# A change to a kernel

A Trainium2 kernel in raw Bass. Each change is traced through the code before it is run; then its result is given, and at the end why.

## The inputs

From the reference program:

~~~python
D_MODEL = 1024
BATCH = 1
SEQ = 256
DEPTH = 2
CHUNK = 64
Q_BLOCK = 128
RMS_EPS = 1e-6
ROPE_THETA = 10000.0
NEG_INF = -1e30
A_HEADS = 16
A_KV_HEADS = 2
A_GROUP = A_HEADS // A_KV_HEADS
A_HEAD_DIM = 64
A_WINDOW = 128
A_WIN_CHUNKS = A_WINDOW // CHUNK
B_HEADS = 8
B_Q_LORA = 384
B_KV_LORA = 256
B_NOPE = 64
B_ROPE = 32
B_V = 64
B_QK = B_NOPE + B_ROPE
D_FF = 4 * D_MODEL
IN_SPLITS = (A_HEADS * A_HEAD_DIM, A_KV_HEADS * A_HEAD_DIM, A_KV_HEADS * A_HEAD_DIM,
             B_Q_LORA, B_KV_LORA + B_ROPE, D_MODEL, D_MODEL)
IN_COLS = sum(IN_SPLITS)
IN_OFFSETS = tuple(int(v) for v in np.cumsum(IN_SPLITS)[:-1])
kernel_name = "hybrid_swa_sink_mla_gated_encoder"
_drawn_inputs = setup_inputs
def setup_inputs(seed: int = 0) -> dict:
    key = jax.random.key(seed)
    ks = jax.random.split(key, 24)
    def w(k, shape, fan_in):
        return jax.random.normal(k, shape, jnp.float32) * fan_in ** -0.5
    def gain(k, n):
        return 1.0 + 0.05 * jax.random.normal(k, (DEPTH, n), jnp.float32)
    x = jax.random.normal(ks[0], (BATCH, SEQ, D_MODEL), jnp.float32)
    positions = jnp.broadcast_to(jnp.arange(SEQ, dtype=jnp.int32)[None, :], (BATCH, SEQ))
    return {
        "x": x,
        "positions": positions,
        "g_mix_pre": gain(ks[1], D_MODEL),
        "g_mix_post": gain(ks[2], D_MODEL),
        "g_mlp_pre": gain(ks[3], D_MODEL),
        "g_mlp_post": gain(ks[4], D_MODEL),
        "w_in": w(ks[5], (DEPTH, D_MODEL, IN_COLS), D_MODEL),
        "b_gate": 0.1 * jax.random.normal(ks[6], (DEPTH, 2, D_MODEL), jnp.float32),
        "sinks": 0.5 * jax.random.normal(ks[7], (DEPTH, A_HEADS), jnp.float32),
        "q_norm": gain(ks[8], B_Q_LORA),
        "kv_norm": gain(ks[9], B_KV_LORA),
        "w_uq": w(ks[10], (DEPTH, B_Q_LORA, B_HEADS * B_QK), B_Q_LORA),
        "w_ukv": w(ks[11], (DEPTH, B_KV_LORA, B_HEADS * (B_NOPE + B_V)), B_KV_LORA),
        "w_oa": w(ks[12], (DEPTH, A_HEADS * A_HEAD_DIM, D_MODEL), A_HEADS * A_HEAD_DIM),
        "w_ob": w(ks[13], (DEPTH, B_HEADS * B_V, D_MODEL), B_HEADS * B_V),
        "w_out": w(ks[14], (DEPTH, D_MODEL, D_MODEL), D_MODEL),
        "w_mlp_in": w(ks[15], (DEPTH, D_MODEL, D_FF), D_MODEL),
        "w_mlp_out": w(ks[16], (DEPTH, D_FF, D_MODEL), D_FF),
    }
def setup_inputs(seed=0):
    import zlib
    import numpy as np
    out = dict(_drawn_inputs(seed))
    spreads = {}
    factors = {'sinks': 8.0}
    for name, (base, spread) in spreads.items():
        noise = np.random.default_rng([zlib.crc32(name.encode()), seed]).standard_normal(out[name].shape)
        drawn = base * np.exp(spread * noise) if base else spread * noise
        out[name] = __import__('jax').numpy.asarray(drawn.astype(out[name].dtype))
    for name, factor in factors.items():
        out[name] = (out[name] * factor).astype(out[name].dtype)
    return out
~~~

## The kernel

This version passes the check below. Parts that the changes do not touch are left out, as marked.

~~~python
from contextlib import ExitStack
import concourse.bass as bass
import numpy as np
from concourse import mybir
F32 = mybir.dt.float32
F32R = mybir.dt.float32r
I32 = mybir.dt.int32
BF16 = mybir.dt.bfloat16
ALU = mybir.AluOpType
ACT = mybir.ActivationFunctionType
AX = mybir.AxisListType.X
P = 128
D = 1024
SEQ = 256
DEPTH = 2
CHUNK = 64
TT = SEQ // P
KD = D // P
EPS = 1e-6
THETA = 10000.0
NEG = -1e30
AH, AKV, AD = 16, 2, 64
AG = AH // AKV
BH, BQL, BKL, BN, BR, BV = 8, 384, 256, 64, 32, 64
BQK = BN + BR
# ... lines 26 to 31 stand in the diff
SCALE_A = AD ** -0.5
SCALE_B = BQK ** -0.5
NCHUNK = SEQ // CHUNK
BK = BQK + NCHUNK
NPAIR = AG // 2
NGAIN = KD + KD + KQ + KV
# ... lines 38 to 44 stand in the diff
NL = len(LOADS)
NP = 2 * NL
RAW = 4
RING = 4
MJ = DFF // COL
L_MLP = 32
L_LOOP = L_MLP + 6
# ... lines 52 to 59 stand in the diff
    return (0, cut) if p % 2 == 0 else (cut, nk)
QUANTA = ([("A", 1, 0, 0, NPAIR), ("A", 0, 0, 0, 8), ("A", 1, 1, NPAIR, NPAIR)]
          + [("A", c, g, NPAIR * g, NPAIR) for g in range(AKV) for c in (2, 3)]
          + [("B", 0, 0, h, 4) for h in (0, 4)] + [("B", 1, 0, h, 2) for h in (0, 2, 4, 6)])
NQ = len(QUANTA)
NA = sum(q[0] == "A" for q in QUANTA)
CONST_STEPS = 10
NROUND = 10
P_STEP = 28
# ... lines 69 to 72 left out
def fill_order():
    out = [("x", t, h) for t in range(TT) for h in range(2)]
    out += [("cq", 0), ("cq", 1), ("angles",), ("ckv",), ("kA",), ("kpe",), ("qpe",)]
# ... lines 76 to 81 left out
FILLS = fill_order()
NF = len(FILLS)
FILL = {name: i for i, name in enumerate(FILLS)}
HI_KINDS = ("x", "cq", "ckv", "mix", "xm", "h")
HI_FILL = {name: i for i, name in enumerate(f for f in FILLS if f[0] in HI_KINDS)}
# ... lines 87 to 93 stand in the diff
SUM_PARTS = [(n, h) for n in SUMS for h in range(2 if n[0] in ("mixpost", "mlppost") else 1)]
NPART = len(SUM_PARTS)
WIDTH = {"x": D, "cq": BQL, "ckv": BKL, "mixpost": D, "xm": D, "mlppost": D}
class Pos:
    def __init__(self, l, j=None):
        self.l, self.j = l, j
    def count(self, per_layer, n, per_j=0):
        value = self.l * per_layer + n
        return value if self.j is None else value + self.j * per_j
class Steps:
    def __init__(self, eng, sem, per_layer=0, per_j=0):
        self.eng, self.sem, self.per_layer, self.per_j, self.n, self.pos = eng, sem, per_layer, per_j, 0, None
# ... lines 106 to 109 left out
def build(nc, x_d, pos_d, g_mix_pre, g_mix_post, g_mlp_pre, g_mlp_post, w_in, b_gate, sinks_d, q_norm,
          kv_norm, w_uq, w_ukv, w_oa, w_ob, w_out, w_mlp_in, w_mlp_out, out_d):
    ctx = ExitStack()
    with ctx:
        def sb(name, shape, dt=F32):
            return ctx.enter_context(nc.sbuf_tensor(name, shape, dt))
        def sem(name):
            return ctx.enter_context(nc.semaphore(name))
        raw = sb("raw", [P, RAW, 4 * COL])
        w_hi = sb("w_hi", [P, RING, 2 * COL], F32R)
        w_lo = sb("w_lo", [P, RING, 2 * COL], F32R)
        s1_both = sb("s1_both", [P, 2, KD, SEQ], F32R)
        s1_hi, s1_lo = s1_both[:, 0], s1_both[:, 1]
        s2_hi = sb("s2_hi", [P, KD, SEQ], F32R)
        s2_lo = sb("s2_lo", [P, KD, SEQ], F32R)
# ... lines 125 to 131 left out
        latent = sb("latent", [P, TT, BQL + BKL + BR])
        k_a = tok[:, 1, COL:D].rearrange("p (t g c) -> p t g c", t=TT, g=AKV)
# ... lines 134 to 139 left out
        qT_b = sb("qT_b", [BK, BH, SEQ])
# ... lines 141 to 159 left out
        gain_rows, gain_rest = post_g[0:DEPTH * KD, 0, 0:P], post_g[0:DEPTH * (NGAIN - KD), 1, 0:P]
# ... lines 161 to 170 left out
        acc = [ctx.enter_context(nc.psum_tensor(f"acc{i}", [P, COL], F32)) for i in range(4)]
        sc = [ctx.enter_context(nc.psum_tensor(f"sc{i}", [P, COL], F32)) for i in range(2)]
        tp = [ctx.enter_context(nc.psum_tensor(f"tp{i}", [P, COL], F32)) for i in range(2)]
        raw_full = [sem(f"raw_full{i}") for i in range(RAW)]
        hi_ready = sem("hi_ready")
        lo_ready = sem("lo_ready")
        piece_used = sem("piece_used")
# ... lines 178 to 181 left out
        x_loaded = [sem(f"x_loaded{t}") for t in range(TT)]
        x_ready = [sem(f"x_ready{t}") for t in range(TT)]
        sums_ready = sem("sums_ready")
        rstd_ready = sem("rstd_ready")
        latent_out = sem("latent_out")
        proj_out = sem("proj_out")
        q_multiplied = sem("q_multiplied")
        angle_rows = sem("angle_rows")
        pool_roped = sem("pool_roped")
# ... lines 191 to 212 left out
        first_loaded = sem("first_loaded")
# ... lines 214 to 216 left out
        rest_loaded = sem("rest_loaded")
# ... lines 218 to 237 left out
        def raw_view(p):
            n, N = p // 2, LOADS[p // 2][2]
            k0, k1 = piece_rows(p)
# ... lines 241 to 247 left out
        def split_view(buf, p):
            k0, k1 = piece_rows(p)
# ... lines 250 to 274 left out
        h_banks = sc + tp
        def q_col(i):
            kind, t, g, h, n = QUANTA[i]
            return t * AKV * NPAIR + h if kind == "A" else TT * AH + t * BH + h
# ... lines 279 to 289 left out
            steps.link(eng.tensor_tensor(tmp, q[:, :, ::-1, :], sn, ALU.mult))
            steps.link(eng.tensor_tensor(q, q, cs, ALU.mult))
            return eng.tensor_tensor(q, q, tmp, ALU.add)
        block = ctx.enter_context(nc.Block())
        @block.sync
# ... lines 295 to 304 stand in the diff
            def load(pos, n, src, wait=True):
                _, nk, N = LOADS[n]
                if wait:
                    raw_free(pos, n)
                sp.dma_start(raw[:, n % RAW, 0:nk * N].rearrange("p (k n) -> p k n", k=nk),
                             src.rearrange("(k p) n -> p k n", p=P)).then_inc(raw_full[n % RAW], 16)
            for l in range(DEPTH):
# ... lines 312 to 318 stand in the diff
                            raw_free(pos, n)
                            for k in range(KQ):
                                sp.dma_start(raw[:, n % RAW, k * BH * (d1 - d0):(k + 1) * BH * (d1 - d0)]
                                             .rearrange("p (h d) -> p h d", h=BH),
                                             heads[:, k, :, d0:d1]).then_inc(raw_full[n % RAW], 16)
                            n += 1
                    for h in range(2):
# ... lines 326 to 339 stand in the diff
                    n += 1
                sp.dma_start(bias_g[:, :], b_gate[l].rearrange("a d -> (a d)").partition_broadcast(P))\
                    .then_inc(bias_loaded, 16)
                for c in range(4):
                    if c == 3:
                        for i, src in enumerate((g_mix_post, g_mlp_post)):
                            sp.dma_start(post_g[:, i, :], src[l].partition_broadcast(P)).then_inc(post_loaded, 16)
                    for h in range(2):
                        load(pos, n, w[h * COL:(h + 1) * COL, C_GATE + c * COL:C_GATE + (c + 1) * COL])
                        n += 1
                for src, h, c in ((w_oa, 0, 0), (w_oa, 1, 0), (w_oa, 0, 1), (w_ob, 0, 0), (w_oa, 1, 1), (w_ob, 0, 1),
                                  (w_out, 0, 0), (w_out, 0, 1), (w_out, 1, 0), (w_out, 1, 1)):
                    load(pos, n, src[l][h * COL:(h + 1) * COL, c * COL:(c + 1) * COL])
                    n += 1
                assert n == L_MLP
                def mlp_in(pos, n, j):
                    for h in range(2):
                        load(pos, n + h, w_mlp_in[l][h * COL:(h + 1) * COL, bass.ts(j, COL)])
                def mlp_out(pos, n, j):
                    for c in range(2):
                        load(pos, n + c, w_mlp_out[l][bass.ts(j, COL), c * COL:(c + 1) * COL])
# ... lines 361 to 363 left out
                with sp.Fori(0, LOOP_J) as j:
# ... lines 365 to 372 left out
            for t in range(TT):
                for c in range(2):
                    sp.wait_ge(x_ready[t], 4 * DEPTH + c + 1)
                    cols = slice(c * COL, (c + 1) * COL)
                    sp.dma_start(out_d[0, t * P:(t + 1) * P, cols], x[:, t, cols]).then_inc(stored[2 * t + c], 16)
            for done in stored:
                sp.wait_ge(done, 16)
        @block.gpsimd
        def _(pool):
# ... lines 382 to 402 left out
            def to_rstd(pos, name):
                c = SUMS[name]
                v = var[:, c:c + 1]
                pool.wait_ge(sums_ready, pos.count(NPART, SUM_PARTS.index((name, 0)) + 1))
                steps.link(g.tensor_tensor(v, sums[:, 0, c:c + 1], norm_k[:, 0], ALU.add))
                if (name, 1) in SUM_PARTS:
                    pool.wait_ge(sums_ready, pos.count(NPART, SUM_PARTS.index((name, 1)) + 1))
                    steps.link(g.tensor_tensor(v, v, sums[:, 1, c:c + 1], ALU.add))
                g.tensor_tensor(rstd[:, c:c + 1], v, norm_k[:, 1], ALU.pow).then_inc(rstd_ready, 1)
            def pool_rope(q, heads, half, t, stride):
                return rope(g, steps, gate_a[:, 1, 0:COL], q, heads, half, t, stride)
# ... lines 414 to 447 left out
            for l in range(DEPTH):
# ... lines 449 to 452 left out
                    to_rstd(pos, ("x", t))
                if l == 0:
                    pool.wait_ge(rstd_ready, TT)
                    chunk_rows(qT_b[BQK:BK, :, :], 0, 0, 1.0, 0.0)
                    chunk_rows(kT_b[BQK:BK, :, :], 1 - NCHUNK, 0, 0.0, NEG)
# ... lines 458 to 464 stand in the diff
                        c = SUMS[(name, t)]
# ... lines 466 to 473 stand in the diff
                    scale = rstd[:, SUMS[("x", t)]:SUMS[("x", t)] + 1].unsqueeze(2).to_broadcast([P, 4, AD // 2])
                    for a, table in enumerate((cost[:, t, :], sint[:, t, 1, :])):
                        ins = g.tensor_tensor(scaled_cs[:, a, t], table.unsqueeze(1).to_broadcast([P, 4, AD // 2]), scale,
# ... lines 477 to 493 stand in the diff
                    pool_rope(qb, BH, BR // 2, t, 2).then_inc(pool_roped, 1)
                    pool.wait_ge(pool_roped, pos.count(6, 2 * POOL_ROPED["qB"] + t + 1))
                pool.wait_ge(bank_done(("kpe",)), bank_turn(pos, ("kpe",)))
                g.tensor_copy(kT_b[BN:BQK, 1:BH, :], kT_b[BN:BQK, 0:1, :].to_broadcast([BR, BH - 1, SEQ]))\
# ... lines 498 to 507 left out
                pool.wait_ge(rstd_ready, pos.count(NSUM, c + 2))
# ... lines 509 to 520 left out
        def _(act):
# ... lines 522 to 530 left out
                s.activation(turns[:, :, :], ang[:, :, :], ACT.Sin, scale=0.5).then_inc(sines, 1)
                act.wait_ge(sines, 2)
                s.activation(neg_m[:, 0:1], turns[:, 0, 0:1], ACT.Exp)
            def hi(pos, upto):
                while state[0] <= upto:
# ... lines 536 to 542 stand in the diff
                    act.wait_ge(piece_used, pos.count(NP, p + 1, 8))
                    src, high = in_order(p, raw_view(p), split_view(w_hi, p))
                    s.copy(high, src).then_inc(hi_ready, 1)
                    state[0] += 1
            def turned_hi(pos, name):
                act.wait_ge(tp_full, pos.count(NF, FILL[name] + 1))
                b, kind = bank(name), name[0]
                if kind == "ckv":
                    for t in range(TT):
                        for k in range(KV):
                            i = 2 * t + k
                            ins = s.activation(s2_hi[:, KQ + k, t * P:(t + 1) * P], b[:, i * P:(i + 1) * P], ACT.Copy,
# ... lines 555 to 557 left out
                h, _, k0, nk, t = stationary(name)
                dst = h[:, k0:k0 + nk, t * P:(t + 1) * P]
                src = b[:, 0:nk * P].rearrange("p (k n) -> p k n", k=nk)
                col = {"x": G_PRE + k0, "xm": G_MLP + k0, "cq": G_QN}.get(kind)
                if col is None:
                    s.activation(dst, src, ACT.Copy, scale=0.5 if kind == "mix" else 1.0).then_inc(tp_hi, 1)
                    return
                for k in range(nk):
                    ins = s.activation(dst[:, k, :], src[:, k, :], ACT.Copy, scale=gain[:, col + k:col + k + 1])
                ins.then_inc(tp_hi, 1)
            def turned_copy(pos, name):
# ... lines 569 to 572 left out
                elif name[0] == "kA":
# ... lines 574 to 583 left out
            def nope_copy(dst, h0, src):
                for odd in range(2):
                    ins = s.copy(dst[0:BN, h0 + odd:h0 + 4:2, :],
                                 src[odd * BN:(odd + 1) * BN, :].rearrange("p (h n) -> p h n", h=2))
                ins.then_inc(proj_out, 1)
            def y_high(pos, yi):
                act.wait_ge(pv_done, pos.count(NQ, YLAST[yi] + 1))
                h, _, k0, nk, t = stationary(("y", yi))
                s.copy(h[:, k0:k0 + nk, t * P:(t + 1) * P], acc[2 + yi % 2][:, :].rearrange("p (k n) -> p k n", k=nk))\
                    .then_inc(y_hi, 1)
            def sum_squares(name, part, src):
                c = SUMS[name]
                scale = rstd2_mean[:, name[1]:name[1] + 1] if name[0] == "mlppost" else WIDTH[name[0]] ** -0.5
                return s.activation(squares[:, name[1], part * COL:part * COL + src.free_size()], src, ACT.Square,
                                    scale=scale, accum_out=sums[:, part, c:c + 1])
            def sum_x(pos, name, at):
                act.wait_ge(x_loaded[name[1]], 16)
                act.wait_ge(x_ready[name[1]], pos.count(4, at))
                sum_squares(name, 0, x[:, name[1], :]).then_inc(sums_ready, 1)
            def rs(name):
                c = SUMS[name]
                return rstd[:, c:c + 1]
            def wait_rstd(pos, name):
                act.wait_ge(rstd_ready, pos.count(NSUM, SUMS[name] + 1))
            def used(pos, p, per_j=8):
                act.wait_ge(piece_used, pos.count(NP, RING + p + 1, per_j))
            def post_sums(pos, name, p, between=None):
                t = name[1]
                for c in range(2):
# ... lines 613 to 616 left out
                    sum_squares(name, c, acc[2 * c + t][:, :]).then_inc(sums_ready, 1)
# ... lines 618 to 629 left out
            def h_hi_of(pos, j, k0, p):
                if p is not None:
                    used(pos, p)
                for b in range(2):
                    act.wait_ge(h_ready, pos.count(TT * MJ, TT * j + b + 1, TT))
                    s.copy(s2_hi[:, k0 + 2 * b:k0 + 2 * b + 2, :], bank_of_h(tok, b)).then_inc(h_hi, 1)
            def exps(pos, i):
# ... lines 637 to 642 left out
                for a in range(n):
                    ins = s.activation(probs[:, i % 2, a * w:(a + 1) * w], sc[i % 2][:, a * w:(a + 1) * w],
# ... lines 645 to 648 left out
            for l in range(DEPTH):
                pos = Pos(l)
                if l == 0:
                    act.wait_ge(gains_now, 1)
                    turned_hi(pos, ("x", 0, 0))
                    hi(pos, 1)
                turned_hi(pos, ("x", 0, 1))
                hi(pos, 3)
# ... lines 657 to 659 left out
                    sum_x(pos, ("x", t), 2)
                hi(pos, 6)
                for t in range(TT):
                    act.wait_ge(latent_out, pos.count(2 * TT, t + 1))
                    sum_squares(("cq", t), 0, latent[:, t, 0:BQL]).then_inc(sums_ready, 1)
# ... lines 665 to 678 stand in the diff
                        s.activation(v_ends[early, 1], v[late], ACT.Copy, scale=rs(("x", t))[late])
                        for half, rows in enumerate((early, late)):
# ... lines 681 to 691 stand in the diff
                hi(pos, 20)
                used(pos, 17)
                for t in range(TT):
                    s.copy(gate_b[:, t, 0:BH * BR], sc[0][:, t * BH * BR:(t + 1) * BH * BR]).then_inc(proj_out, 1)
# ... lines 696 to 702 stand in the diff
                hi(pos, 25)
                turned_copy(pos, ("qpe",))
                hi(pos, 26)
                for c, p in ((0, 25), (1, 27)):
                    hi(pos, p + 3 - c)
                    used(pos, p)
                    nope_copy(kT_b, 4 * c, acc[2 * c])
                    for t in range(TT):
                        ins = s.copy(v_b[:, t, 4 * c * BV:4 * (c + 1) * BV], acc[2 * c + 1][:, t * 4 * BV:(t + 1) * 4 * BV])
                    ins.then_inc(proj_out, 1)
                for r in range(NROUND):
                    for i in (2 * r - 1, 2 * r):
# ... lines 715 to 720 left out
                        if i % 2 == 1:
# ... lines 722 to 724 left out
                            hi(pos, P_STEP + 3 + 2 * r)
# ... lines 726 to 794 left out
        def _(dve):
            v = nc.vector
            steps = Steps(dve, vec_step)
            dve.sem_inc(lo_ready, 2 * RAW)
            for done in tp_done:
                dve.sem_inc(done, 1)
# ... lines 801 to 805 left out
            v.tensor_copy(gain[:, 0:KD], gain_all[:, 0, 0:KD]).then_inc(gains_now, 1)
            made = Steps(dve, angle_step)
            def take_rest():
                dve.wait_ge(rest_turned, 1)
                for c, n in GAINS[1:]:
                    ins = v.tensor_copy(gain_all[:, 0:DEPTH, c:c + n],
                                        sc[1][:, DEPTH * (c - KD):DEPTH * (c - KD + n)]
                                        .rearrange("p (l k) -> p l k", l=DEPTH))
                made.link(ins)
                v.tensor_copy(gain[:, KD:NGAIN], gain_all[:, 0, KD:NGAIN]).then_inc(rest_now, 1)
# ... lines 816 to 834 left out
            def lo(pos, upto):
                while state[0] <= upto:
                    p = state[0]
                    dve.wait_ge(hi_ready, pos.count(NP, p + 1, 8))
                    src, high, low = in_order(p, raw_view(p), split_view(w_hi, p).bitcast(F32), split_view(w_lo, p))
                    v.tensor_tensor(low, src, high, ALU.subtract).then_inc(lo_ready, 1)
                    state[0] += 1
            def turned_lo(pos, name):
# ... lines 843 to 854 left out
                h, low, k0, nk, t = stationary(name)
                dst = low[:, k0:k0 + nk, t * P:(t + 1) * P]
                hiv = h[:, k0:k0 + nk, t * P:(t + 1) * P].bitcast(F32)
                src = b[:, 0:nk * P].rearrange("p (k n) -> p k n", k=nk)
                col = {"x": G_PRE + k0, "xm": G_MLP + k0, "cq": G_QN}.get(kind)
                if kind == "mix":
                    v.scalar_tensor_tensor(out=dst, in0=src, scalar=0.5, in1=hiv, op0=ALU.mult,
                                           op1=ALU.subtract).then_inc(bank_done(name), 1)
                elif col is None:
                    v.tensor_tensor(dst, src, hiv, ALU.subtract).then_inc(bank_done(name), 1)
                else:
                    for k in range(nk):
                        ins = v.scalar_tensor_tensor(out=dst[:, k, :], in0=src[:, k, :],
# ... lines 868 to 870 left out
            def h_lo_of(pos, j, k0):
                for b in range(2):
                    dve.wait_ge(h_hi, pos.count(TT * (MJ - 1), TT * (j - 1) + b + 1, TT))
                    kk = slice(k0 + 2 * b, k0 + 2 * b + 2)
# ... lines 875 to 884 left out
                    ins.then_inc(h_summed, 1)
            def turned_copy(pos, name):
                dve.wait_ge(tp_full, pos.count(NF, FILL[name] + 1))
                i = name[1]
                if i >= 2:
# ... lines 890 to 896 stand in the diff
                        to = slice((a + odd) % 2 * AD, ((a + odd) % 2 + 1) * AD)
                        table = turned_cs[rows, a].rearrange("p (c q) -> p c q", c=NCHUNK).unsqueeze(1)\
                            .to_broadcast([AD, 2, NCHUNK, CHUNK])
                        ins = v.tensor_tensor(qT_a[to, c, :, odd, u].rearrange("p c (x q) -> p x c q", x=2), src[rows], table,
                                              ALU.mult)
                ins.then_inc(q_multiplied, 1)
# ... lines 903 to 912 left out
            def y_low(pos, yi):
                dve.wait_ge(y_hi, pos.count(NY, yi + 1))
                h, low, k0, nk, t = stationary(("y", yi))
                v.tensor_tensor(low[:, k0:k0 + nk, t * P:(t + 1) * P], acc[2 + yi % 2][:, :].rearrange("p (k n) -> p k n", k=nk),
                                h[:, k0:k0 + nk, t * P:(t + 1) * P].bitcast(F32), ALU.subtract).then_inc(y_out, 1)
            def used(pos, p):
                dve.wait_ge(piece_used, pos.count(NP, RING + p + 1))
            def rs(name):
                c = SUMS[name]
                return rstd[:, c:c + 1]
            def wait_rstd(pos, name):
                dve.wait_ge(rstd_ready, pos.count(NSUM, SUMS[name] + 1))
# ... lines 925 to 937 left out
            def gate_logits(pos, c):
                used(pos, P_STEP + 4 * c + 3)
                if c == 0:
                    dve.wait_ge(pool_roped, pos.count(6, 6))
# ... lines 942 to 959 left out
            def update_x(pos, name, which, between=None, before=None):
                t = name[1]
                for c in range(2):
                    if c == 1 and before is not None:
                        before()
                    dve.wait_ge(sums_ready, pos.count(NPART, SUM_PARTS.index((name, c)) + 1))
                    src, dst, gain_row = acc[2 * c + t][:, :], probs[:, c, :], post_g[:, which, c * COL:(c + 1) * COL]
                    if name[0] == "mlppost":
                        ins = v.scalar_tensor_tensor(out=dst, in0=src, scalar=rstd2[:, t:t + 1], in1=gain_row,
                                                     op0=ALU.mult, op1=ALU.mult)
                    else:
                        ins = v.tensor_tensor(dst, src, gain_row, ALU.mult)
# ... lines 972 to 975 left out
                for c in range(2):
                    cols = slice(c * COL, (c + 1) * COL)
                    v.scalar_tensor_tensor(out=x[:, t, cols], in0=probs[:, c, :], scalar=rs(name), in1=x[:, t, cols],
# ... lines 979 to 982 left out
            for l in range(DEPTH):
# ... lines 984 to 986 left out
                if l == 0:
                    dve.wait_ge(gains_now, 1)
                    take_angles()
                    lo(pos, 1)
                    turned(pos, ("x", 0, 0))
                    turned(pos, ("x", 0, 1))
# ... lines 993 to 1009 stand in the diff
                lo(pos, 18)
                dve.wait_ge(sinks_loaded, pos.count(16, 16))
                for x_ in range(2):
                    rows = slice(x_ * CHUNK, (x_ + 1) * CHUNK)
                    v.tensor_scalar(neg_sink[rows, :].rearrange("p (u o) -> p u o", o=2),
                                    sink_in[rows, :].rearrange("p (u x o) -> p u x o", x=2, o=2)[:, :, x_], -1.0, None, ALU.mult)
                turned(pos, ("ckv",))
                lo(pos, 20)
# ... lines 1018 to 1020 left out
                lo(pos, 22)
                multiply_q(pos, 0, 1)
                lo(pos, 26)
                used(pos, 23)
                multiply_q(pos, 1, 0)
                lo(pos, 28)
                multiply_q(pos, 1, 1)
                lo(pos, 30)
# ... lines 1029 to 1109 left out
        def _(pe):
# ... lines 1111 to 1115 left out
            nc.tensor.transpose(sc[0][:, 0:n], gain_rows[:, :], ident[0:n, 0:n]).then_inc(gains_turned, 1)
# ... lines 1117 to 1119 left out
            def turn_rest():
                pe.wait_ge(rest_loaded, 16 * (len(GAINS) - 1))
                n = DEPTH * (NGAIN - KD)
                nc.tensor.transpose(sc[1][:, 0:n], gain_rest[:, :], ident[0:n, 0:n]).then_inc(rest_turned, 1)
            def turn(pos, name, blocks):
                b = bank(name)
                pe.wait_ge(bank_done(name), pos.count(NF // 2, FILL[name] // 2 + 1))
                for i, src in reversed(list(enumerate(blocks))):
                    rows = src.free_size()
                    ins = nc.tensor.transpose(b[0:rows, i * P:(i + 1) * P], src, ident[:, :])
                ins.then_inc(tp_full, 1)
            def turned(pos, name):
                pe.wait_ge(bank_done(name), bank_turn(pos, name))
            def product(pos, p, k0, stat, banks, start=False, stop=False, tiles=(0, 1), release=True, mark=None,
                        free=None, between=None):
                a, b = piece_rows(p)
                N = LOADS[p // 2][2]
                h, low = stat
                pe.wait_ge(lo_ready, pos.count(NP, 2 * RAW + p + 1, 8))
                wh = split_view(w_hi, p).rearrange("p (k n) -> p k n", k=b - a)
                wl = split_view(w_lo, p).rearrange("p (k n) -> p k n", k=b - a)
                for t in tiles:
                    if free is not None:
                        free(t)
                    tk = slice(t * P, (t + 1) * P)
                    for k in range(b - a):
                        kk = k0 + a + k
                        if k == 0 and between is not None:
                            between()
                        mm(banks[t][:, 0:N], h[:, kk, tk], wh[:, k, :], start=(start and k == 0), stop=False)
                        mm(banks[t][:, 0:N], h[:, kk, tk], wl[:, k, :], start=False, stop=False)
                        ins = mm(banks[t][:, 0:N], low[:, kk, tk], wh[:, k, :], start=False,
                                 stop=(stop and k == b - a - 1))
                if release:
                    ins.then_inc(piece_used, 1)
                elif mark is not None:
                    ins.then_inc(mark, 1)
            s1, s2, yb = (s1_hi, s1_lo), (s2_hi, s2_lo), (yb_hi, yb_lo)
            def turn_x(pos, kind, t, halves=(0, 1)):
                for h in halves:
                    pe.wait_ge(x_half if t == 0 and h == 0 else x_loaded[t], 16)
                    pe.wait_ge(x_ready[t], pos.count(4, (2 if kind == "xm" else 0) + h + 1))
                    turn(pos, (kind, t, h), [x[:, t, (4 * h + k) * P:(4 * h + k + 1) * P] for k in range(4)])
            def first_product(pos, p0, kind, turned0=False):
                N = LOADS[p0 // 2][2]
                def part(t, xs, ws, pieces, first=False, last=False, release=False):
                    for i in pieces:
                        w = split_view(ws, p0 + i).rearrange("p (k n) -> p k n", k=2)
                        if ws is w_lo:
                            pe.wait_ge(lo_ready, pos.count(NP, 2 * RAW + p0 + i + 1))
# ... lines 1170 to 1200 left out
            def turned_product(pos, p, banks, free=None, between=None):
                for i in range(4):
                    if i == 2 and between is not None:
                        between()
                    pe.wait_ge(lo_ready, pos.count(NP, 2 * RAW + p + i + 1, 8))
                    wh, wl = (split_view(w, p + i).rearrange("p (k n) -> p k n", k=2) for w in (w_hi, w_lo))
                    for f in range(4):
                        if i == 0 and f % 2 == 0 and free is not None:
                            free(f // 2)
                        out, cols = banks[f // 2][:, (f % 2) * SEQ:(f % 2 + 1) * SEQ], slice(f * P, (f + 1) * P)
                        for k in range(2):
                            kk = 2 * i + k
                            mm(out, wh[:, k, cols], s1_hi[:, kk, :], start=(i == 0 and k == 0 and f % 2 == 0), stop=False)
                            mm(out, wh[:, k, cols], s1_lo[:, kk, :], start=False, stop=False)
                            ins = mm(out, wl[:, k, cols], s1_hi[:, kk, :], start=False, stop=(i == 3 and k == 1 and f % 2 == 1))
                    ins.then_inc(piece_used, 1)
            def turned_piece(pos, p, stat, k0, banks, block, first, last, free=None, release=True):
                h, low = stat
                a, b = piece_rows(p)
                pe.wait_ge(lo_ready, pos.count(NP, 2 * RAW + p + 1))
                wh, wl = (split_view(w, p).rearrange("p (k n) -> p k n", k=b - a) for w in (w_hi, w_lo))
                for f in range(2 * len(banks)):
                    if first and f % 2 == 0 and free is not None:
                        free(f // 2)
                    out = banks[f // 2][:, (f % 2) * SEQ:(f % 2 + 1) * SEQ]
                    for k in range(b - a):
                        kk = k0 + a + k
                        mm(out, block(wh, k, f), h[:, kk, :], start=(first and k == 0 and f % 2 == 0), stop=False)
                        mm(out, block(wh, k, f), low[:, kk, :], start=False, stop=False)
                        ins = mm(out, block(wl, k, f), h[:, kk, :], start=False, stop=(last and k == b - a - 1 and f % 2 == 1))
                if release:
                    ins.then_inc(piece_used, 1)
            def token_piece(pos, p, stat, k0, bank, cols, first, last):
                h, low = stat
                a, b = piece_rows(p)
                pe.wait_ge(lo_ready, pos.count(NP, 2 * RAW + p + 1))
# ... lines 1237 to 1274 left out
            def values_a(pos, i):
# ... lines 1276 to 1286 left out
                else:
                    pt = probsT[:, i % 2, :].rearrange("p (a e x q) -> p e a x q", a=2, e=2, x=2)
                    for odd in range(2):
                        rows = slice(odd * AD, (odd + 1) * AD)
                        ins = mm(outs[g][rows], v_ends[:, c - 1, g, :], pt[:, odd], start=True, stop=True)
                ins.then_inc(pv_done, 1)
            def values(pos, i):
# ... lines 1294 to 1300 left out
                y = acc[2 + yi % 2]
                for pair in range(n // 2):
                    cols = slice((h // 2 + pair) * P, (h // 2 + pair + 1) * P)
                    for b in range(w // P):
                        for odd in range(2):
                            a = 2 * pair + odd
# ... lines 1307 to 1310 left out
            def projected(pos, name):
                return lambda t: pe.wait_ge(proj_out, pos.count(10, 2 * PROJ[name] + t + 1))
            def gate_free(pos, name):
                return lambda t: pe.wait_ge(gated_out, pos.count(16, 2 * GATED[name] + t + 1))
            pair = [acc[0:2], acc[2:4]]
# ... lines 1316 to 1352 stand in the diff
                                     first, last, free=free, release=False)
                        if first:
                            free(1)
                        token_piece(pos, p, s2, KQ, pair[c][1], lambda w, k: w[:, k, 4 * BN:COL], first, last)
                turned(pos, ("kA",))
                pe.wait_ge(consts_ready, CONST_STEPS)
                for r in range(NROUND):
                    for i in (2 * r - 1, 2 * r):
                        if i < 2:
                            pe.wait_ge(q_multiplied, pos.count(4, 3 if r == 0 else 4))
# ... lines 1363 to 1369 left out
                    for i in (2 * r, 2 * r + 1):
                        p, free = P_STEP + i, None
                        if i % 4 == 0 and i < 16:
                            free = projected(pos, "ukv0") if i == 0 else gate_free(pos, f"g{i // 4 - 1}")
                        if i < 16:
                            product(pos, p, 4 * (i % 4 // 2), s1, pair[0], i % 4 == 0, i % 4 == 3, free=free)
                        else:
                            product(pos, p, 4 * (i % 4 // 2), s2, sc, i % 4 == 0, i % 4 == 3)
# ... lines 1378 to 1381 left out
                product(pos, 48, 0, s2, pair[1], True, False)
# ... lines 1383 to 1411 left out
                def mlp_in_wide(pos, p):
                    for i in range(4):
                        pe.wait_ge(lo_ready, pos.count(NP, 2 * RAW + p + i + 1, 8))
# ... lines 1415 to 1466 left out
~~~

## The check

Each version is built for the chip and then run in the instruction-level simulator with its race detector on. The run must end, and the outputs must be finite and agree with the reference within bounds. A version can fail by a data race, a semaphore race, a deadlock, NaN or inf, wrong values, a read of memory that it has not written, or a refusal by the build. The simulator fills memory that was never written with NaN and refuses most reads of bytes that still belong to an earlier tile.

## Change 1, to the kernel above

~~~diff
--- before.py
+++ after.py
@@ -26,6 +26,7 @@
 DFF = 4 * D
 COL = 512
 KQ, KV = BQL // P, BKL // P
+L_PE, L_CKV = BQL, BQL + BR
 C_Q, C_KV, C_CQ = 0, AH * AD, AH * AD + 2 * AKV * AD
 C_CKV = C_CQ + BQL
 C_GATE = C_CKV + BKL + BR
@@ -38,7 +39,7 @@
 G_PRE, G_MLP, G_QN, G_KVN = 0, KD, 2 * KD, 2 * KD + KQ
 GAINS = ((G_PRE, KD), (G_MLP, KD), (G_QN, KQ), (G_KVN, KV))
 LOADS = (
-    [("cq", 4, BQL)] * 2 + [("ckv", 4, BKL + BR)] * 2 + [("kv", 4, 2 * AKV * AD)] * 2
+    [("cqpe", 4, BQL + BR)] * 2 + [("kvc", 2, 2 * AKV * AD + BKL)] * 4
     + [("q", 4, COL)] * 2 + [("uqp", KQ, BH * BR)] + [("uqn", KQ, COL)] + [("q", 4, COL)] * 2 + [("ukv", KV, COL)] * 2
     + [("gate", 4, COL)] * 8 + [("oa", 4, COL)] * 3 + [("ob", 4, COL)] + [("oa", 4, COL)] + [("ob", 4, COL)]
     + [("out", 4, COL)] * 4 + [("mlp", 4, COL)] * 32)
@@ -52,8 +53,9 @@
 LOOP_J = MJ - 3
 assert NL == 64 and LOADS[L_MLP][0] == "mlp" and LOADS[L_MLP - 1][0] == "out"
 def transfers(n):
-    upto = sum(KQ if LOADS[m][0] in ("uqp", "uqn") else 1 for m in range(n % RAW, n + 1, RAW))
-    return upto, sum(KQ if LOADS[m][0] in ("uqp", "uqn") else 1 for m in range(n % RAW, NL, RAW))
+    def parts(m):
+        return {"uqp": KQ, "uqn": KQ, "cqpe": 2, "kvc": 2}.get(LOADS[m][0], 1)
+    return sum(parts(m) for m in range(n % RAW, n + 1, RAW)), sum(parts(m) for m in range(n % RAW, NL, RAW))
 def piece_rows(p):
     nk = LOADS[p // 2][1]
     cut = (nk + 1) // 2
@@ -87,7 +89,7 @@
 NHI = len(HI_FILL)
 assert NF % 2 == 0
 PROJ = {n: i for i, n in enumerate(("kv", "uqp", "uqn", "ukv0", "ukv1"))}
-POOL_ROPED = {n: i for i, n in enumerate(("kA", "kpe", "qB"))}
+POOL_ROPED = {n: i for i, n in enumerate(("kpe", "kA", "qB"))}
 GATED = {n: i for i, n in enumerate(("g0", "g1", "g2", "g3", "oa0", "ob0", "oa1", "ob1"))}
 SUMS = {n: i for i, n in enumerate((s, t) for s in ("x", "cq", "ckv", "mixpost", "xm", "mlppost") for t in range(TT))}
 NSUM = len(SUMS)
@@ -295,10 +297,16 @@
         def _(sp):
             sp.dma_start(gain_rows[:, :], g_mix_pre.rearrange("l (k p) -> (l k) p", p=P)).then_inc(gains_loaded, 16)
             sp.dma_start(x[:, 0, 0:COL], x_d[0, 0:P, 0:COL]).then_inc(x_half, 16)
+            def load_columns(n, l, row0, k0, k1, done, ranges):
+                width, at = LOADS[n][2], 0
+                for c0, N in ranges:
+                    sp.dma_start(raw[:, n % RAW, k0 * width:k1 * width].rearrange("p (k n) -> p k n", k=k1 - k0)[:, :, at:at + N],
+                                 w_in[l][row0 + k0 * P:row0 + k1 * P, c0:c0 + N].rearrange("(k p) n -> p k n", p=P))\
+                        .then_inc(done, 16)
+                    at += N
+            cq_pe = ((C_CQ, BQL), (C_CKV + BKL, BR))
             for k0, k1 in (piece_rows(0), piece_rows(1)):
-                sp.dma_start(raw[:, 0, k0 * BQL:k1 * BQL].rearrange("p (k n) -> p k n", k=k1 - k0),
-                             w_in[0][k0 * P:k1 * P, C_CQ:C_CQ + BQL].rearrange("(k p) n -> p k n", p=P))\
-                    .then_inc(first_loaded if k0 == 0 else raw_full[0], 16)
+                load_columns(0, 0, 0, k0, k1, first_loaded if k0 == 0 else raw_full[0], cq_pe)
             sp.dma_start(x[:, 0, COL:D], x_d[0, 0:P, COL:D]).then_inc(x_loaded[0], 16)
             def raw_free(pos, n):
                 sp.wait_ge(lo_ready, pos.count(NP, 2 * n + 2, 8))
@@ -312,7 +320,22 @@
                 pos = Pos(l)
                 w = w_in[l]
                 n = 0
-                for c0, N in ((C_CQ, BQL), (C_CKV, BKL + BR), (C_KV, 2 * AKV * AD), (0, COL), (COL, COL)):
+                for h in range(2):
+                    if l > 0 or h > 0:
+                        raw_free(pos, n)
+                        load_columns(n, l, h * COL, 0, 4, raw_full[n % RAW], cq_pe)
+                    if l == 0 and h == 1:
+                        sp.dma_start(x[:, 1, :], x_d[0, P:2 * P, :]).then_inc(x_loaded[1], 16)
+                    n += 1
+                for q in range(4):
+                    raw_free(pos, n)
+                    load_columns(n, l, 2 * q * P, 0, 2, raw_full[n % RAW], ((C_KV, 2 * AKV * AD), (C_CKV, BKL)))
+                    if l == 0 and q == 1:
+                        for src, (c, k) in list(zip((g_mix_pre, g_mlp_pre, q_norm, kv_norm), GAINS))[1:]:
+                            sp.dma_start(gain_rest[DEPTH * (c - KD):DEPTH * (c - KD + k), :],
+                                         src.rearrange("l (k p) -> (l k) p", p=P)).then_inc(rest_loaded, 16)
+                    n += 1
+                for c0, N in ((0, COL), (COL, COL)):
                     if n == 8:
                         heads = w_uq[l].rearrange("(k p) (h d) -> p k h d", p=P, h=BH)
                         for d0, d1 in ((BN, BQK), (0, BN)):
@@ -326,14 +349,7 @@
                         if n == 6:
                             raw_free(pos, n)
                             sp.dma_start(sink_in[:, :], sinks_d[l].partition_broadcast(P)).then_inc(sinks_loaded, 16)
-                        if l > 0 or n > 0:
-                            load(pos, n, w[h * COL:(h + 1) * COL, c0:c0 + N], wait=n != 6)
-                        if l == 0 and n == 1:
-                            sp.dma_start(x[:, 1, :], x_d[0, P:2 * P, :]).then_inc(x_loaded[1], 16)
-                        if l == 0 and n == 3:
-                            for src, (c, k) in list(zip((g_mix_pre, g_mlp_pre, q_norm, kv_norm), GAINS))[1:]:
-                                sp.dma_start(gain_rest[DEPTH * (c - KD):DEPTH * (c - KD + k), :],
-                                             src.rearrange("l (k p) -> (l k) p", p=P)).then_inc(rest_loaded, 16)
+                        load(pos, n, w[h * COL:(h + 1) * COL, c0:c0 + N], wait=n != 6)
                         n += 1
                 for c in range(2):
                     load(pos, n, w_ukv[l][:, c * COL:(c + 1) * COL])
@@ -458,7 +474,7 @@
                     for half in range(2):
                         consts.link(g.memset(v_first[half * CHUNK:(half + 1) * CHUNK, :, (1 - half) * AD:(2 - half) * AD], 0.0))
                     assert consts.n == CONST_STEPS
-                for name, c0, N in (("cq", 0, BQL), ("ckv", BQL, BKL)):
+                def scale_latents(name, c0, N):
                     for t in range(TT):
                         to_rstd(pos, (name, t))
                     for t in range(TT):
@@ -466,8 +482,9 @@
                         pool.wait_ge(rstd_ready, pos.count(NSUM, c + 1))
                         rows = latent[:, t, c0:c0 + N]
                         g.tensor_tensor(rows, rows, rstd[:, c:c + 1].to_broadcast([P, N]), ALU.mult).then_inc(latent_scaled, 1)
+                scale_latents("cq", 0, BQL)
                 if l == 0:
-                    pool.wait_ge(rstd_ready, 3 * TT)
+                    pool.wait_ge(rstd_ready, 2 * TT)
                     tables()
                 pool.wait_ge(rstd_ready, pos.count(NSUM, TT))
                 for t in range(TT):
@@ -477,17 +494,18 @@
                                               ALU.mult)
                 ins.then_inc(angle_rows, 1)
                 for t in range(TT):
+                    pool.wait_ge(latent_out, pos.count(2 * TT, t + 1))
+                    kp = latent[:, t, L_PE:L_PE + BR]
+                    pool_rope(kp.rearrange("p (h c d) -> p h c d", h=1, c=2), 1, BR // 2, t, 2).then_inc(pool_roped, 1)
+                    pool.wait_ge(pool_roped, pos.count(6, 2 * POOL_ROPED["kpe"] + t + 1))
+                for t in range(TT):
                     pool.wait_ge(proj_out, pos.count(10, 2 * PROJ["kv"] + t + 1))
                     halves = k_a[:, t, :, :].rearrange("p h (u c d) -> p h u c d", u=2, c=2)
                     steps.link(pool_rope(halves[:, :, 0], AKV, AD // 2, t, 1))
                     g.tensor_copy(halves[:, :, 1, 0], halves[:, :, 0, 1])
                     g.tensor_scalar(halves[:, :, 1, 1], halves[:, :, 0, 0], -1.0, None, ALU.mult).then_inc(pool_roped, 1)
-                    pool.wait_ge(pool_roped, pos.count(6, t + 1))
-                for t in range(TT):
-                    pool.wait_ge(latent_out, pos.count(2 * TT, TT + t + 1))
-                    kp = latent[:, t, BQL + BKL:BQL + BKL + BR]
-                    pool_rope(kp.rearrange("p (h c d) -> p h c d", h=1, c=2), 1, BR // 2, t, 2).then_inc(pool_roped, 1)
-                    pool.wait_ge(pool_roped, pos.count(6, 2 * POOL_ROPED["kpe"] + t + 1))
+                    pool.wait_ge(pool_roped, pos.count(6, 2 * POOL_ROPED["kA"] + t + 1))
+                scale_latents("ckv", L_CKV, BKL)
                 for t in range(TT):
                     pool.wait_ge(proj_out, pos.count(10, 2 * PROJ["uqp"] + t + 1))
                     qb = gate_b[:, t, 0:BH * BR].rearrange("p (h c d) -> p h c d", h=BH, c=2)
@@ -536,7 +554,7 @@
                     p = state[0]
                     n = p // 2
                     if pos.l == 0 and pos.j is None and p == 0:
-                        act.wait_ge(first_loaded, 16)
+                        act.wait_ge(first_loaded, 32)
                     elif p % 2 == 0 or p == 1:
                         loads, in_layer = transfers(n)
                         act.wait_ge(raw_full[n % RAW], pos.count(16 * in_layer, 16 * loads, 16))
@@ -665,14 +683,11 @@
                 hi(pos, 10)
                 if l == 0:
                     take_sines()
-                hi(pos, 11)
-                for t in range(TT):
-                    act.wait_ge(latent_out, pos.count(2 * TT, TT + t + 1))
-                    sum_squares(("ckv", t), 0, latent[:, t, BQL:BQL + BKL]).then_inc(sums_ready, 1)
                 hi(pos, 14)
                 used(pos, 11)
                 for t in range(TT):
-                    v = acc[t][:, AKV * AD:2 * AKV * AD].rearrange("p (g d) -> p g d", g=AKV)
+                    act.wait_ge(latent_out, pos.count(2 * TT, TT + t + 1))
+                    v = acc[2 + t][:, AKV * AD:2 * AKV * AD].rearrange("p (g d) -> p g d", g=AKV)
                     early, late = slice(0, CHUNK), slice(CHUNK, P)
                     s.activation(v_ends[:, 2 * t], v, ACT.Copy, scale=rs(("x", t)))
                     if t == 0:
@@ -681,11 +696,14 @@
                             s.activation(v_first[rows, :, half * AD:(half + 1) * AD], v[early], ACT.Copy, scale=rs(("x", t))[early])
                     else:
                         s.activation(v_ends[late, 1], v[early], ACT.Copy, scale=rs(("x", t))[early])
-                    s.activation(k_a[:, t, :, 0:AD], acc[t][:, 0:AKV * AD].rearrange("p (g d) -> p g d", g=AKV), ACT.Copy,
+                    s.activation(k_a[:, t, :, 0:AD], acc[2 + t][:, 0:AKV * AD].rearrange("p (g d) -> p g d", g=AKV), ACT.Copy,
                                  scale=rs(("x", t))).then_inc(proj_out, 1)
                 act.wait_ge(rest_now, 1)
                 turned_hi(pos, ("cq", 0))
                 turned_hi(pos, ("cq", 1))
+                for t in range(TT):
+                    act.wait_ge(latent_out, pos.count(2 * TT, TT + t + 1))
+                    sum_squares(("ckv", t), 0, latent[:, t, L_CKV:L_CKV + BKL]).then_inc(sums_ready, 1)
                 hi(pos, 18)
                 turned_copy(pos, ("angles",))
                 turned_hi(pos, ("ckv",))
@@ -696,7 +714,7 @@
                 hi(pos, 22)
                 used(pos, 19)
                 for u in range(2):
-                    nope_copy(qT_b, 4 * u, acc[u])
+                    nope_copy(qT_b, 4 * u, acc[2 + u])
                 hi(pos, 23)
                 turned_copy(pos, ("kA",))
                 turned_copy(pos, ("kpe",))
@@ -890,7 +908,7 @@
                     dve.wait_ge(pv_done, pos.count(NQ, i - 1))
                 v.tensor_copy(probsT[:, i % 2, :], bank(name)[:, :]).then_inc(bank_done(name), 1)
             def multiply_q(pos, c, u):
-                src = (acc[2:4], sc)[c][u][:, :].rearrange("p (x c q) -> p x c q", x=2, c=NCHUNK)
+                src = (acc[0:2], sc)[c][u][:, :].rearrange("p (x c q) -> p x c q", x=2, c=NCHUNK)
                 for odd in range(2):
                     rows = slice(odd * AD, (odd + 1) * AD)
                     for a in range(2):
@@ -993,17 +1011,18 @@
                 lo(pos, 3)
                 turned(pos, ("x", 1, 0))
                 turned(pos, ("x", 1, 1))
-                for n0, (c0, N, pair, p) in enumerate(((0, BQL, 0, 3), (BQL, BKL + BR, 1, 7))):
+                for n0, (c0, N, pair, p, at) in enumerate(((0, BQL + BR, 0, 3, 0), (L_CKV, BKL, 1, 11, 2 * AKV * AD))):
+                    if l == 0 and n0 == 1:
+                        lo(pos, 11)
+                        take_rest()
                     lo(pos, p + 3)
                     if n0 == 0:
                         for t in range(TT):
                             wait_rstd(pos, ("x", t))
                     used(pos, p)
                     for t in range(TT):
-                        v.tensor_scalar(latent[:, t, c0:c0 + N], acc[2 * pair + t][:, 0:N], rs(("x", t)), None,
+                        v.tensor_scalar(latent[:, t, c0:c0 + N], acc[2 * pair + t][:, at:at + N], rs(("x", t)), None,
                                         ALU.mult).then_inc(latent_out, 1)
-                    if l == 0 and n0 == 0:
-                        take_rest()
                 lo(pos, 14)
                 turned(pos, ("cq", 0))
                 turned(pos, ("cq", 1))
@@ -1316,37 +1335,38 @@
             for l in range(DEPTH):
                 pos = Pos(l)
                 first_product(pos, 0, "x", turned0=l > 0)
-                for i, p in enumerate(range(4, 8)):
-                    product(pos, p, 4 * (i // 2), s1, pair[1], i == 0, i == 3)
-                    if l == 0 and i == 0:
+                for i, p in enumerate(range(4, 12)):
+                    product(pos, p, 2 * (i // 2), s1, pair[1], i == 0, i == 7)
+                    if l == 0 and i == 4:
                         turn_rest()
                 def latent_free(n):
                     return lambda t: pe.wait_ge(latent_out, pos.count(2 * TT, n * TT + t + 1))
-                for i, p in enumerate(range(8, 12)):
-                    product(pos, p, 4 * (i // 2), s1, pair[0], i == 0, i == 3, free=latent_free(0) if i == 0 else None)
                 for t in range(TT):
                     pe.wait_ge(latent_scaled, pos.count(2 * TT, t + 1))
                     turn(pos, ("cq", t), [latent[:, t, k * P:(k + 1) * P] for k in range(KQ)])
-                turned_product(pos, 12, pair[1], free=latent_free(1))
+                turned_product(pos, 12, pair[0], free=latent_free(0))
                 pe.wait_ge(angle_rows, pos.count(1, 1))
                 turn(pos, ("angles",), [scaled_cs[:, a, t].rearrange("p r i -> p (r i)") for a in range(2) for t in range(TT)])
                 pe.wait_ge(latent_scaled, pos.count(2 * TT, 2 * TT))
-                turn(pos, ("ckv",), [latent[:, t, BQL + k * P:BQL + (k + 1) * P] for t in range(TT) for k in range(KV)])
+                turn(pos, ("ckv",), [latent[:, t, L_CKV + k * P:L_CKV + (k + 1) * P] for t in range(TT) for k in range(KV)])
+                def latents_and_keys(t):
+                    latent_free(1)(t)
+                    projected(pos, "kv")(t)
                 for p in (16, 17):
                     token_piece(pos, p, s2, 0, sc[0], lambda w, k: w[:, k, :], p == 16, p == 17)
                 for p in (18, 19):
-                    turned_piece(pos, p, s2, 0, pair[0], lambda w, k, f: w[:, k, f * P:(f + 1) * P], p == 18, p == 19,
-                                 free=projected(pos, "kv"))
-                pe.wait_ge(pool_roped, pos.count(6, 2 * POOL_ROPED["kpe"] + 2))
+                    turned_piece(pos, p, s2, 0, pair[1], lambda w, k, f: w[:, k, f * P:(f + 1) * P], p == 18, p == 19,
+                                 free=latents_and_keys)
+                pe.wait_ge(pool_roped, pos.count(6, 2 * POOL_ROPED["kA"] + 2))
                 turn(pos, ("kA",), [k_a[:, t, g, :] for g in range(AKV) for t in range(TT)])
-                turn(pos, ("kpe",), [latent[:, t, BQL + BKL:BQL + BKL + BR] for t in range(TT)])
+                turn(pos, ("kpe",), [latent[:, t, L_PE:L_PE + BR] for t in range(TT)])
                 pe.wait_ge(proj_out, pos.count(10, 2 * PROJ["uqp"] + 2))
                 def turn_q_pe():
                     pe.wait_ge(pool_roped, pos.count(6, 2 * POOL_ROPED["qB"] + 2))
                     turn(pos, ("qpe",), [gate_b[:, t, b * P:(b + 1) * P] for b in range(2) for t in range(TT)])
                 turned_product(pos, 20, sc, between=turn_q_pe)
                 turned(pos, ("ckv",))
-                for c, free in enumerate((projected(pos, "uqn"), lambda t: pe.wait_ge(q_multiplied, pos.count(4, t + 1)))):
+                for c, free in enumerate((lambda t: pe.wait_ge(q_multiplied, pos.count(4, t + 1)), projected(pos, "uqn"))):
                     for p in (24 + 2 * c, 25 + 2 * c):
                         first, last = p % 2 == 0, p % 2 == 1
                         turned_piece(pos, p, s2, KQ, pair[c][0:1], lambda w, k, f: w[:, k, f * P:(f + 1) * P],
~~~

### Trace

1. Hunks in order.
- `L_PE`=384, `L_CKV`=416: `latent` becomes cq 0:384, kpe 384:416, ckv 416:672.
- `LOADS`: n=0,1 `cqpe` (4×416), n=2..5 `kvc` (2×512).
- `transfers`: two DMAs counted for `cqpe` and `kvc`, on `raw_full`.
- `POOL_ROPED`: kpe 0, kA 1.
- Sync: `load_columns`; split first load on `first_loaded`/`raw_full[0]`; new loops for n=0..5; `gain_rest` loads at q==1.
- Pool: `scale_latents`; `tables()` wait now `2*TT`; order kpe rope, kA rope, ckv scaling.
- Scalar: `first_loaded` 32; v and k read from `acc[2+t]` after a new `latent_out` wait; ckv sums moved later; `nope_copy(qT_b)` from `acc[2+u]`.
- Vector: `multiply_q` from `acc[0:2]`; ckv from `acc[2+t][:, 256:512]` after piece 11; `take_rest` moved.
- Tensor: pieces 4..11 into `pair[1]`, 12..15 into `pair[0]`, 18,19 into `pair[1]`; `turn_rest` at piece 8; `free` functions swapped.

2. Sizes and indices. A `cqpe` load is 4×416=1664 ≤ 2048 floats of a raw slot; a piece is 2×416=832 ≤ 1024; N=416 fits one bank. A `kvc` load has nk=2, cut=1, so each piece is one k row of 512. In `product(pos, p, 2*(i//2), ...)`, kk=k0+a: p=4 gives 0, p=5 gives 1, p=6 gives 2, p=11 gives 7. The load takes rows from `2*q*P`, k 0..1, so q=3 covers k-tiles 6 and 7, matching. Columns are k 0:128, v 128:256, ckv 256:512, which agrees with `at`=256 and the Scalar slices. NL=2+4+2+1+1+2+2+8+6+4+32=64.

3. Do `raw_full` counts agree with the DMAs? Slot 0, layer 0: n=0 puts two DMAs (rows 0..1) on `first_loaded` (32, wait 32) and two on `raw_full[0]`. `transfers(0)` gives 2, so p=1 waits 32. n=4 adds two: wait 64; n=8 adds KQ=3: wait 112. Layer 1, n=0 issues two DMAs, equal to `parts`. Slot 1: n=1 waits 32, n=5 waits 64. Can a later load's increments fill an earlier count, the hazard that the Trainium skill's "DMA: Bandwidth & Descriptors" describes for a shared semaphore? n=4 is issued after `raw_free`, `lo_ready` ≥ 10 with a seed of 8, meaning lo of pieces 0 and 1 is done, and those follow the wait for 32. Each wait therefore names a full total.

4. Vector order in layer 0, second trip of the loop: `lo(11)`, `take_rest`, `lo(14)`, `used(11)`, ckv writes. The printed `act.wait_ge(piece_used, pos.count(NP, p + 1, 8))` together with `used` adding `RING` implies a seed of 4 (the seeding line is left out), so hi(14) needs piece 10 consumed. `take_rest` needs `turn_rest`, issued after piece 8, which needs lo(8), done before. `rest_loaded` DMAs follow `raw_free(3)`, threshold 8, met by the seed. hi(11) needs piece 7. Tensor pieces 4..11 wait only on `lo_ready`. No cycle forms.

5. Does the later ckv chain deadlock? Scalar: hi(14), `used(11)`, `latent_out` 3 and 4, kv copies (`proj_out` 1, 2), `rest_now`, `turned_hi(cq)`, ckv sums, hi(18). Pool: cq scaling, `angle_rows`, kpe rope, kA rope (`proj_out` 1, 2), then `scale_latents("ckv")` on `sums_ready` 5, 6. Tensor: cq turns after piece 11, `turned_product(12)` needs lo(15), which comes from Vector `lo(18)` after `turned(cq)`, and hi(15) comes after the ckv sums, which need only `latent_out` 4. hi(18) needs piece 14, which needs lo(14), issued earlier. The ckv turn waits `latent_scaled` 4, supplied by Pool without Tensor help beyond piece 11. The chain runs through.

6. Counter orders. `sums_ready`: x, cq, ckv remains the Scalar issue order, matching `SUM_PARTS`. `rstd_ready`: x (1,2), cq (3,4), ckv (5,6); the wait before `tables()` at 4 equals the count reached after cq, where 6 would have hung. `pool_roped`: kpe 1,2; kA 3,4; qB 5,6, each followed by a Pool self-wait. Tensor waits 4 before the kA and kpe turns, covering both ropes. `latent_scaled`: cq 1,2, ckv 3,4.

7. PSUM `acc[2]`, `acc[3]` are now read by both Vector (ckv columns) and Scalar (k, v). The Trainium skill's "PSUM — Partial Sum Buffer" states that two engines reading one bank at once collide, even at disjoint columns. For t=0 Scalar waits `latent_out` 3, incremented by Vector's read of `acc[2]`; Vector is then on `acc[3]`, another bank. For t=1 the wait is 4. The next Tensor write, piece 18, runs `latents_and_keys(f//2)` at f=0 and f=2: `latent_out` 3/4 and `proj_out` 1/2. The `proj_out` increment sits on the last Scalar read of that bank, with the Scalar queue strict FIFO by the same page. Both readers precede the overwrite.

8. `acc[0:2]`. Pieces 0..3 write cqpe; Vector reads 0:416 (`latent_out` 1, 2). `turned_product(12)` waits `latent_free(0)`. `multiply_q(pos, 0, u)` reads them; the call for u=0 and its `used` line are left out; `lo(22)` before u=1 implies hi(22), hence piece 18 consumed, later than piece 15. Pieces 24,25 (c=0) write `pair[0]` after `q_multiplied` 1 (`free(0)` at f=0) and 2 (`free(1)`). Pieces 26,27 write `pair[1]` after `proj_out` 5 and 6, the two `nope_copy(qT_b, ..., acc[2+u])`, which follow `used(19)`. The swap of `free` matches the swap of banks.

9. Moved SBUF reads. The kpe rope reads `latent[:, t, 384:416]`, written by the first Vector trip, wait `latent_out` t+1. Scalar's cq sum reads 0:384, disjoint. It needs `cost`/`sint`, from `tables()` just above. The cq turn reads 0:384 and the ckv turn 416:672 after `latent_scaled` 4. The ckv sum reads after `latent_out` 3/4, and Pool's in-place scaling follows through `sums_ready`. The kA rope and kpe rope share the `gate_a` scratch; the self-wait on `pool_roped` 2 separates them. `scale_latents("ckv")` touches `var`, `rstd` and `latent`, which the ropes do not write in those ranges.

10. `sc[1]` in layer 0: `turn_rest` writes it, `take_rest` reads it after `rest_turned`; the next write is `turned_product(20)`, needing lo(20), issued by Vector after `take_rest` and after `made.link(ins)`. `rest_now` precedes `turned_hi(cq)` through the printed wait, and Vector's `turned(cq)` follows hi. `made` counts: `take_angles` still precedes `take_rest` in Vector order.

11. Removed blocks. Scalar loses `hi(11)` (absorbed in hi(14)) and the early ckv sum, whose `latent_out` wait reappears at the kv copies. `take_sines` stands after hi(10) and before kv; whether `tables()` depends on Vector lines moved is left out, but Pool reaches it earlier with no new dependency printed. `first_product` takes `N` from `LOADS`, now 416; its body is partly left out.

12. Weighing. Shapes, DMA counts, counter orders and bank swaps agree on every printed line, and no cycle was found. The riskiest new access is the Scalar read of `acc[2+t]` beside Vector's ckv read, closed by `act.wait_ge(latent_out, pos.count(2 * TT, TT + t + 1))`. The forecast is a pass, with residual risk in the lines left out.

Verdict before the run: it passes the check (chance of passing: 80 in 100).

### Result

The version passed the check. It also gave the right result on a Trainium2 chip.

## Why change 1 passed

A near version failed with a data race:

~~~text
PsumBankConflict: PSUM bank conflict (core 0): DVE READ(acc2) and the earlier Activation READ(acc2) both use PSUM bank 2, partitions 0-31, and nothing orders them: the earlier instruction is Activation instruction #45 and engine DVE is only synchronized with Activation instructions through #40.
Prior Instruction I-989 : ACT Activation out=[dt.float32@tok_set+1536:[[2048, 128], [128, 2], [1, 64]]] in=[dt.float32@acc2_set:[[512, 128], [1, 128]], 0, dt.float32@rstd_set:[[12, 128], [1, 1]], 0] func=ActivationFunctionType.Copy  update:S[proj_out]++1
[cut]
~~~

From that version to this one:

~~~diff
--- before.py
+++ after.py
@@ -687,4 +687,5 @@
                 used(pos, 11)
                 for t in range(TT):
+                    act.wait_ge(latent_out, pos.count(2 * TT, TT + t + 1))
                     v = acc[2 + t][:, AKV * AD:2 * AKV * AD].rearrange("p (g d) -> p g d", g=AKV)
                     early, late = slice(0, CHUNK), slice(CHUNK, P)
~~~

The change merges the key, value and `ckv` projections into one product in `pair[1]`, so `acc[2 + t]` now has two readers. VectorE takes columns 256:512 in `v.tensor_scalar(latent[:, t, c0:c0 + N], acc[2 * pair + t][:, at:at + N], ...)`, and ScalarE copies columns 0:256. Both start after `used(pos, 11)`, which orders each behind TensorE but not against the other.

The deciding rule is in the Trainium skill's "PSUM — Partial Sum Buffer": two engines on one bank and quadrant at once collide, reads against reads and disjoint columns included. The message agrees.

`act.wait_ge(latent_out, pos.count(2 * TT, TT + t + 1))` at the head of the copy loop closes it. In layer 0, count 3 comes from VectorE's read of `acc[2]` and count 4 from `acc[3]`, so ScalarE enters each bank after VectorE has finished with it.

Without that line the near version gave `PsumBankConflict` on `acc2`. I-989 reads `acc2_set`, writes `tok_set` and increments `proj_out`: the `k_a` copy for t=0. The VectorE side is named only as `READ(acc2)`, likely the `ckv` read. The same wait before the `ckv` sums stands after the copies and cannot order them. Before the change the copies read `acc[t]` while `ckv` sat in `acc[2:4]`. The near version on a chip: not run.

The trace in hindsight. The forecast was right. Step 7 decided it: it found the two readers of `acc[2]` and `acc[3]`, cited the bank rule, and closed on `latent_out` 3 and 4. Step 12 named that same wait, the one the near version lacks. One clause of step 5 is false: `latent_scaled` 4 does need TensorE beyond piece 11, because Pool waits for the `ckv` sums, which ScalarE issues after `turned_hi(pos, ("cq", 1))`, and that waits for TensorE's `cq` turns. Those turns precede the `ckv` turn in TensorE's order, so the step's conclusion of no deadlock stands.

Step 4 rested on the unprinted seed of `piece_used`, step 8 on the unprinted `multiply_q` call for u=0 of the first bank pair, step 11 on the unprinted body of `tables()` and the partly printed body of `first_product`, and step 10 partly on `take_angles`. The pass settles these doubts for the simulator's run; the chip run gave the right result.

To carry over. When projections are merged into one PSUM bank that VectorE and ScalarE both evacuate, check that one reader's first access is ordered after the other's read of that bank, as here by a wait on a semaphore which that read increments. A shared wait on the matmul and disjoint columns do not separate them.
